# A change to a kernel

A Trainium2 kernel in raw Bass. Each change is traced through the code before it is run; then its result is given, and at the end why.

## The inputs

From the reference program:

~~~python
D_MODEL = 2048
BATCH = 1
SEQ = 256
DEPTH = 2
N_A_LAYERS = max(1, DEPTH // 2)
N_B_LAYERS = DEPTH - N_A_LAYERS
D_SGU = D_MODEL
SGU_CHUNK = 128
SGU_GROUPS = 16
SGU_GROUP_DIM = D_SGU // SGU_GROUPS
HEAD_DIM = 128
N_HEADS = D_MODEL // HEAD_DIM
MOBA_BLOCK = 256
MOBA_TOPK = 3
Q_CHUNK = 8
D_FF = -(-8 * D_MODEL // (3 * 256)) * 256
EPS = 1e-6
kernel_name = "yoco_sgu_moba_hybrid"
_drawn_inputs = setup_inputs
def setup_inputs(seed: int = 0) -> dict:
    key = jax.random.key(seed)
    ks = iter(jax.random.split(key, 32))
    f32 = jnp.float32
    nrm = lambda shape, scale: jax.random.normal(next(ks), shape, f32) * scale
    gain = lambda shape: 1.0 + 0.02 * jax.random.normal(next(ks), shape, f32)
    return {
        "x": jax.random.normal(next(ks), (BATCH, SEQ, D_MODEL), f32),
        "a_norm": gain((N_A_LAYERS, D_MODEL)),
        "a_w_in": nrm((N_A_LAYERS, D_MODEL, 2 * D_SGU), D_MODEL ** -0.5),
        "a_ln_g": gain((N_A_LAYERS, D_SGU)),
        "a_ln_b": nrm((N_A_LAYERS, D_SGU), 0.02),
        "a_w_s": nrm((N_A_LAYERS, SGU_GROUPS, SGU_CHUNK, SGU_CHUNK), SGU_CHUNK ** -0.5),
        "a_b_s": gain((N_A_LAYERS, SGU_GROUPS, SGU_CHUNK)),
        "a_w_out": nrm((N_A_LAYERS, D_SGU, D_MODEL), D_SGU ** -0.5),
        "kv_norm": gain((D_MODEL,)),
        "w_k": nrm((D_MODEL, D_MODEL), D_MODEL ** -0.5),
        "w_v": nrm((D_MODEL, D_MODEL), D_MODEL ** -0.5),
        "k_norm": gain((HEAD_DIM,)),
        "b_norm": gain((N_B_LAYERS, D_MODEL)),
        "b_w_q": nrm((N_B_LAYERS, D_MODEL, D_MODEL), D_MODEL ** -0.5),
        "b_q_norm": gain((N_B_LAYERS, HEAD_DIM)),
        "b_w_o": nrm((N_B_LAYERS, D_MODEL, D_MODEL), D_MODEL ** -0.5),
        "ffn_norm": gain((DEPTH, D_MODEL)),
        "ffn_w_gate": nrm((DEPTH, D_MODEL, D_FF), D_MODEL ** -0.5),
        "ffn_w_up": nrm((DEPTH, D_MODEL, D_FF), D_MODEL ** -0.5),
        "ffn_w_down": nrm((DEPTH, D_FF, D_MODEL), D_FF ** -0.5),
    }
def setup_inputs(seed=0):
    import zlib
    import numpy as np
    out = dict(_drawn_inputs(seed))
    spreads = {}
    factors = {'a_norm': 3.049,
     'a_ln_g': 7.11,
     'a_ln_b': 6.998,
     'a_b_s': 4.636,
     'kv_norm': 8.0,
     'k_norm': 8.0,
     'b_norm': 8.0,
     'b_q_norm': 8.0,
     'ffn_norm': 3.37}
    for name, (base, spread) in spreads.items():
        noise = np.random.default_rng([zlib.crc32(name.encode()), seed]).standard_normal(out[name].shape)
        drawn = base * np.exp(spread * noise) if base else spread * noise
        out[name] = __import__('jax').numpy.asarray(drawn.astype(out[name].dtype))
    for name, factor in factors.items():
        out[name] = (out[name] * factor).astype(out[name].dtype)
    return out
~~~

## The kernel

This version passes the check below. Parts that the changes do not touch are left out, as marked.

~~~python
from contextlib import ExitStack
import concourse.bass as bass
from concourse import mybir
F32 = mybir.dt.float32
F32R = mybir.dt.float32r
ACT = mybir.ActivationFunctionType
ALU = mybir.AluOpType
AX_X = mybir.AxisListType.X
P = 128
CH = 512
HG = 2
RAW = 4
RING = 4
# ... lines 14 to 18 left out
class Tally:
    def __init__(self, engine, sem):
        self.engine, self.sem = engine, sem
        self.base = self.n = self.per = 0
        self.i = None
    def inc(self, instruction):
        instruction.then_inc(self.sem, 1)
        self.n += 1
        return instruction
    def wait(self):
        count = self.base + self.n
        self.engine.wait_ge(self.sem, count if self.i is None else self.i * self.per + count)
    def enter(self, i, per, first=0):
        self.base, self.n = self.base + self.n - first * per, 0
# ... lines 33 to 36 left out
def yoco_kernel(nc, x, a_norm, a_w_in, a_ln_g, a_ln_b, a_w_s, a_b_s, a_w_out, kv_norm, w_k, w_v, k_norm,
                b_norm, b_w_q, b_q_norm, b_w_o, ffn_norm, ffn_w_gate, ffn_w_up, ffn_w_down, out):
    _, S, D = x.shape
    F = ffn_w_gate.shape[2]
    G = a_w_s.shape[1]
    TT = S // P
    KB = D // P
    FB = F // P
    NC = D // CH
    NF = F // CH
    HPC = CH // P
    assert TT == 2 and KB == 16 and NC == 4 and G == KB and HPC == 4 and k_norm.shape[0] == P
    assert a_w_s.shape[2] == P and FB % 4 == 0 and (2 * FB // HG) % RING == 0
    PHASES = [("v", NC, KB), ("u", NC, KB), ("wout", NC, KB), ("gu0", 2 * NF, KB), ("down0", NC, FB),
              ("qkv", 3 * NC, KB), ("wo", NC, KB), ("gu1", 2 * NF, KB), ("down1", NC, FB)]
    hg_before, slot_before = {}, {}
    hg, slots = 0, [0] * RAW
    for name, units, kb in PHASES:
        hg_before[name], slot_before[name] = hg, list(slots)
        hg += units * kb // HG
        per_body = (1 if kb == KB else 2) * kb // (2 * HG)
        for g in range(units * kb // (2 * HG)):
# ... lines 59 to 72 left out
    x_tiles = x[0, :, :].rearrange("(t p) n -> p t n", p=P)
    out_tiles = out[0, :, :].rearrange("(t p) n -> p t n", p=P)
    with ExitStack() as ctx:
        def sb(name, shape, dt, scope=ctx):
            return scope.enter_context(nc.sbuf_tensor(name, shape, dt))
        def sem(name):
            return ctx.enter_context(nc.semaphore(name))
        sb("edge_low", [P, (-FIRST % LINE) // 4], F32)
        raw = sb("raw", [P, RAW, 2 * HG, CH], F32)
        w_hi = sb("w_hi", [P, RING, HG, CH], F32R)
        w_lo = sb("w_lo", [P, RING, HG, CH], F32R)
        a_hi = sb("a_hi", [P, KB, S], F32R)
        a_lo = sb("a_lo", [P, KB, S], F32R)
        res = sb("res", [P, TT, D], F32)
        stage = sb("stage", [P, TT, CH], F32)
        ident = sb("ident", [P, P], F32)
        junk_b = sb("junk_b", [P, CH], mybir.dt.bfloat16)
        gains = sb("gains", [P, 6 * KB], F32)
        head_gain = sb("head_gain", [P, 2], F32)
# ... lines 92 to 103 left out
        A_NORM, KV_NORM, B_NORM, FFN0, FFN1, B_S = (n * KB for n in range(6))
        with ExitStack() as part:
            g_hi = sb("g_hi", [P, KB, S], F32R, part)
            g_lo = sb("g_lo", [P, KB, S], F32R, part)
# ... lines 108 to 111 left out
            u_nat = sb("u_nat", [P, TT, CH], F32, part)
        with ExitStack() as part:
            w_s_nat = sb("w_s_nat", [P, G, P], F32, part)
            junk_a = sb("junk_a", [P, D], F32, part)
            rows = sb("rows", [5 * KB, P], F32, part)
            a_row = sb("a_row", [KB, P], F32, part)
        with ExitStack() as part:
            h_hi = sb("h_hi", [P, FB, S], F32R, part)
            h_lo = sb("h_lo", [P, FB, S], F32R, part)
        with ExitStack() as part:
            o_hi = sb("o_hi", [P, KB, S], F32R, part)
            o_lo = sb("o_lo", [P, KB, S], F32R, part)
            val = sb("val", [P, TT, D], F32, part)
            k_nat = sb("k_nat", [P, TT, HPC, P], F32, part)
            q_nat = sb("q_nat", [P, TT, HPC, P], F32, part)
            kT = sb("kT", [P, HPC, S], F32, part)
            qT = sb("qT", [P, HPC, S], F32, part)
            sq_nat = sb("sq_nat", [P, TT, HPC, P], F32, part)
            mask = sb("mask", [P, 3, P], F32, part)
            score = sb("score", [P, 3, P], F32, part)
            prob = sb("prob", [P, 3, P], F32, part)
            probT = sb("probT", [P, 3, P], F32, part)
        acc = [[ctx.enter_context(nc.psum_tensor(f"acc{s}_{t}", [P, CH], F32)) for t in range(TT)] for s in range(3)]
        tr = [ctx.enter_context(nc.psum_tensor(f"tr{j}", [P, CH], F32)) for j in range(2)]
        x_banks = [tr, acc[2], acc[1], tr]
        raw_landed = [sem(f"raw_landed{s}") for s in range(RAW)]
        hi_split = sem("hi_split")
        lo_split = sem("lo_split")
        w_used = sem("w_used")
        staged = sem("staged")
        transposed = sem("transposed")
        lhs_hi = sem("lhs_hi")
        lhs_lo = sem("lhs_lo")
        res_saved = sem("res_saved")
        x_landed = [sem(f"x_landed{c}") for c in range(NC)]
# ... lines 147 to 152 stand in the diff
        sums_ready = sem("sums_ready")
        ms_ready = sem("ms_ready")
        rstd_ready = sem("rstd_ready")
        wsT_done, wsT_ready = sem("wsT_done"), sem("wsT_ready")
        v_ready, mv_ready, ln_rstd_ready, ln_done = sem("v_ready"), sem("mv_ready"), sem("ln_rstd_ready"), sem("ln_done")
        u_ready, mixed = sem("u_ready"), sem("mixed")
        silu_ready = sem("silu_ready")
        val_ready = sem("val_ready")
        kq_raw, kq_squared, kq_ss, kq_rs = sem("kq_raw"), sem("kq_squared"), sem("kq_ss"), sem("kq_rs")
        kq_normed, kq_transposed, kq_ready = sem("kq_normed"), sem("kq_transposed"), sem("kq_ready")
        scored, maxed, exped = sem("scored"), sem("maxed"), sem("exped")
        probT_done, probT_ready, pv_done, head_out = sem("probT_done"), sem("probT_ready"), sem("pv_done"), sem("head_out")
        pool_step, act_step, dve_step = sem("pool_step"), sem("act_step"), sem("dve_step")
        stored = sem("stored")
        block = ctx.enter_context(nc.Block())
        @block.sync
        def _(sp):
            def load(slot, src, prev_hg):
                if prev_hg is not None:
                    sp.wait_ge(lo_split, prev_hg)
                sp.dma_start(raw[:, slot, :, :], src).then_inc(raw_landed[slot], 16)
            def load_unit(w, col, hg0, after_down=False):
                for j in range(KB // 4):
                    back = 2 if after_down and j < 2 else 6
                    load(j, w[:, 4 * j:4 * j + 4, bass.ds(col, CH)], hg0 + 2 * j - back)
            sp.dma_start(a_row[:, :], a_norm[0, :].rearrange("(k p) -> k p", p=P)).then_inc(a_row_landed, 16)
# ... lines 179 to 186 stand in the diff
                load(j, w_in_v[:, 4 * j:4 * j + 4, 0:CH], None)
            with sp.Fori(1, NC) as i:
                load_unit(w_in_v, i * CH, i * 8)
            with sp.Fori(0, NC) as i:
                load_unit(w_in_u, i * CH, i * 8 + hg_before["u"])
            with sp.Fori(0, NC) as i:
                load_unit(w_out_k, i * CH, i * 8 + hg_before["wout"])
            def gate_up(layer):
                base = hg_before[f"gu{layer}"]
                with sp.Fori(0, NF) as i:
                    load_unit(w_gate_k[layer], i * CH, i * 16 + base)
                    load_unit(w_up_k[layer], i * CH, i * 16 + (base + 8))
            def down(layer):
                base = hg_before[f"down{layer}"]
                per = FB // 4
                for c0 in range(0, NC, 2):
                    for g in range(2 * per):
                        hg0 = base + c0 * FB // HG + 2 * g
# ... lines 205 to 207 left out
                        load(g % RAW, w_down_k[layer][:, k:k + 4, c * CH:(c + 1) * CH], hg0 - back)
# ... lines 209 to 214 left out
            with sp.Fori(1, NC) as i:
                load_unit(w_v_k, i * CH, i * 24 + base)
                load_unit(w_k_k, i * CH, i * 24 + (base + 8))
                load_unit(w_q_k, i * CH, i * 24 + (base + 16))
            for n, (c, g) in enumerate(WO_FIRST):
                load(n % RAW, w_o_k[:, 4 * g:4 * g + 4, c * CH:(c + 1) * CH], hg_before["wo"] + 2 * n - 6)
            with sp.Fori(2, NC) as i:
                load_unit(w_o_k, i * CH, i * 8 + hg_before["wo"])
            gate_up(1)
            down(1)
            for c in range(NC):
                sp.wait_ge(staged, batches["out"] + c + 1 - NC)
                sp.dma_start(out_tiles[:, :, c * CH:(c + 1) * CH], res[:, :, c * CH:(c + 1) * CH])\
                    .then_inc(stored, 16)
            sp.wait_ge(stored, 16 * NC)
        @block.gpsimd
        def _(pool):
            step = Tally(pool, pool_step)
            step.inc(nc.gpsimd.memset(ident[:, :], 0.0))
            step.inc(nc.gpsimd.memset(power[:, :], -0.5))
# ... lines 235 to 240 stand in the diff
                nc.gpsimd.tensor_tensor(dst, dst, power[:, 0:dst.shape[1]], ALU.pow).then_inc(done, 1)
            def norm(n):
                pool.wait_ge(ms_ready, n + 1)
                inverse_root(rstd[:, n, :], rstd[:, n, :], 1.0 / D, EPS, rstd_ready)
            norm(0)
            pool.dma_start(w_s_nat[:, :, :], a_w_s[0, :, :, :].rearrange("g t s -> t g s")).then_inc(ws_landed, 16)
            pool.dma_start(ln_gain[:, :], a_ln_g[0, :].partition_broadcast(P)).then_inc(ln_landed, 16)
            pool.dma_start(ln_bias[:, :], a_ln_b[0, :].partition_broadcast(P)).then_inc(ln_landed, 16)
            pool.wait_ge(ws_landed, 16)
            nc.gpsimd.affine_select(out=w_s_nat[:, :, :], in_=w_s_nat[:, :, :], compare_op=ALU.is_ge, fill=0.0,
                                    base=0, pattern=[[0, G], [-1, P]], channel_multiplier=1).then_inc(ws_masked, 1)
            pool.wait_ge(mv_ready, 1)
# ... lines 253 to 260 left out
            def head_norms(i):
                for n, (scale, eps) in enumerate(((1.0 / P, EPS), (1.0, EPS * P))):
                    pool.wait_ge(kq_ss, i * 2 + (n + 1))
                    src = head_ss[:, n, :, :].rearrange("p t h -> p (t h)")
                    dst = head_rs[:, n, :, :].rearrange("p t h -> p (t h)")
                    inverse_root(dst, src, scale, eps, kq_rs)
            for i in range(NC):
                head_norms(i)
            norm(3)
        @block.scalar
        def _(act):
            step = Tally(act, act_step)
            slot_n = list(slot_before["v"])
# ... lines 274 to 281 stand in the diff
                src = raw[:, raw_slot, (j % 2) * HG:(j % 2 + 1) * HG, :]
                dst = w_hi[:, j % RING, :, :]
                if gain is None:
                    nc.scalar.activation(dst, src, ACT.Copy).then_inc(hi_split, 1)
                    return
                for k in range(HG):
                    kb = HG * (j % (KB // HG)) + k
                    ins = nc.scalar.activation(dst[:, k, :], src[:, k, :], ACT.Copy,
                                               scale=gains[:, gain + kb:gain + kb + 1])
                ins.then_inc(hi_split, 1)
            def unit(m0, counts, hooks, j0=0, n=KB // HG, gain=None):
                for j in range(n):
# ... lines 294 to 302 left out
            def lhs_hi_part(b, hi, kb, gain=None, banks=tr):
                act.wait_ge(transposed, b + 1)
                for j in range(2):
                    if gain is None:
                        dst = hi[:, bass.ds(kb + 2 * j, 2), :].rearrange("p k s -> p (k s)")
                        ins = nc.scalar.activation(dst, banks[j][:, :], ACT.Copy)
                    else:
                        for k in range(2):
                            kk = kb + 2 * j + k
                            ins = nc.scalar.activation(hi[:, kk, :], banks[j][:, k * S:(k + 1) * S], ACT.Copy,
                                                       scale=gains[:, gain + kk:gain + kk + 1])
                ins.then_inc(lhs_hi, 1)
            def save_chunk(n, c, b):
                act.wait_ge(staged, b + 1 - NC)
                nc.scalar.activation(res[:, :, c * CH:(c + 1) * CH], stage[:, :, :], ACT.Copy)
                step.inc(nc.scalar.activation(junk_b[:, :], stage[:, 0, :], ACT.Square,
                                              accum_out=sums[:, n, 0, c:c + 1]))
# ... lines 320 to 343 stand in the diff
                act.wait_ge(w_used, hg_before["v"] + 8 * (c + 1))
                act.wait_ge(rstd_ready, 1)
                for t in range(TT):
                    ins = nc.scalar.activation(v_nat[:, t, c * CH:(c + 1) * CH], acc[c % 2][t][:, :],
                                               ACT.Gelu_apprx_tanh, scale=rstd[:, 0, t:t + 1])
                ins.then_inc(v_ready, 1)
            def x_squares(t):
                if t:
                    step.wait()
# ... lines 353 to 368 stand in the diff
                else:
                    hooks = {3: [lambda c=c: read_v(c - 1)]}
                unit(hg_before["v"] + 8 * c, landed(NC, n=c), hooks)
            advance(NC)
            def take_wsT():
                act.wait_ge(wsT_done, 1)
                for n, bank in enumerate((tr[0], tr[1], acc[2][0], acc[2][1])):
                    ins = nc.scalar.activation(w_sT[:, 4 * n:4 * n + 4, :].rearrange("p g s -> p (g s)"),
                                               bank[:, :], ACT.Copy)
                ins.then_inc(wsT_ready, 1)
            def read_u(c):
# ... lines 380 to 382 left out
                for t in range(TT):
                    ins = nc.scalar.activation(u_nat[:, t, :], acc[c % 2][t][:, :],
                                               ACT.Gelu_apprx_tanh, scale=rstd[:, 0, t:t + 1])
# ... lines 386 to 392 left out
            for c in range(NC):
                hooks = {3: [lambda c=c: save_chunk(1, c - 1, batches["x1"] + c - 1) if c else read_u(NC - 1)],
                         7: [lambda c=c: lhs_hi_part(batches["x1"] + c - 1, a_hi, HPC * (c - 1), FFN0) if c
# ... lines 396 to 398 left out
            def gate_up(layer, norm, last_save, last_lhs):
                base, b0 = hg_before[f"gu{layer}"], batches[f"h{layer}"]
                def read_gate(i):
# ... lines 402 to 404 left out
                    for t in range(TT):
                        ins = nc.scalar.activation(stage[:, t, :], acc[0][t][:, :], ACT.Silu,
                                                   scale=rstd[:, norm, t:t + 1])
                    ins.then_inc(silu_ready, 1)
                def body(i, first):
                    n = 0 if first else 2
                    gate_hooks = {3: [last_save] if first else [],
                                  7: [last_lhs] if first else
                                  [lambda: lhs_hi_part(i + (b0 - 1), h_hi, i * HPC - HPC)]}
                    ii = None if first else i
# ... lines 415 to 420 left out
            gate_up(0, 1, lambda: save_chunk(1, NC - 1, batches["x1"] + NC - 1),
                    lambda: lhs_hi_part(batches["x1"] + NC - 1, a_hi, HPC * (NC - 1), FFN0))
            def down(layer):
                base, b0 = hg_before[f"down{layer}"], batches["x2"]
                n = FB // HG
                for c in range(NC):
# ... lines 427 to 438 left out
                    elif layer == 0:
                        hooks = {3: [lambda c=c: save_chunk(2, c - 1, b0 + c - 1)],
                                 7: [lambda c=c: lhs_hi_part(b0 + c - 1, a_hi, HPC * (c - 1))]}
# ... lines 442 to 446 left out
            def read_val(i):
                act.wait_ge(w_used, i * 24 + (base + 8))
                act.wait_ge(rstd_ready, 3)
                for t in range(TT):
                    ins = nc.scalar.activation(val[:, t, bass.ds(i * CH, CH)], acc[0][t][:, :], ACT.Copy,
                                               scale=rstd[:, 2, t:t + 1])
                ins.then_inc(val_ready, 1)
            def read_kq(i, n):
                act.wait_ge(w_used, i * 24 + (base + 16 + 8 * n))
                dst = (k_nat, q_nat)[n]
                for t in range(TT):
                    ins = nc.scalar.activation(dst[:, t, :, :].rearrange("p h d -> p (h d)"), acc[1 + n][t][:, :],
                                               ACT.Copy, scale=rstd[:, 2, t:t + 1])
                ins.then_inc(kq_raw, 1)
                act.wait_ge(kq_raw, i * 2 + (n + 1))
                if n == 0:
                    if not isinstance(i, int):
# ... lines 464 to 469 left out
            def take_kqT(i, n):
                act.wait_ge(kq_transposed, i * 2 + (n + 1))
                dst = (kT, qT)[n]
                for j in range(2):
                    ins = nc.scalar.activation(dst[:, 2 * j:2 * j + 2, :].rearrange("p h s -> p (h s)"),
                                               tr[j][:, :], ACT.Copy, scale=head_gain[:, n:n + 1])
                ins.then_inc(kq_ready, 1)
            def exps(i, h):
                act.wait_ge(maxed, i * HPC + (h + 1))
                for t, (a, b) in enumerate(((0, 1), (1, 3))):
# ... lines 480 to 483 left out
            def take_probT(i, h):
                act.wait_ge(probT_done, i * HPC + (h + 1))
                nc.scalar.activation(probT[:, :, :].rearrange("p n s -> p (n s)"), tr[1][:, 0:3 * P], ACT.Copy)\
# ... lines 487 to 496 left out
            def qkv_body(i, first):
                ii = None if first else i
                hooks = {} if first else attention_hooks(i - 1)
                hooks[3] = [lambda: save_chunk(2, NC - 1, batches["x2"] + NC - 1)] if first else [lambda: read_kq(i - 1, 1)]
                if first:
                    hooks[7] = [lambda: lhs_hi_part(batches["x2"] + NC - 1, a_hi, HPC * (NC - 1))]
                    act.wait_ge(hgain_landed, 32)
                hooks[11] = [lambda: read_val(i)] + hooks.get(11, [])
                hooks[19] = hooks.get(19, []) + [lambda: read_kq(i, 0)]
                for n, gain in enumerate((KV_NORM, KV_NORM, B_NORM)):
# ... lines 507 to 518 left out
            unit(hg_before["wo"], [16 * (slot_n[n % RAW] + n // RAW + 1) for n in range(len(WO_FIRST))], hooks, n=16)
            def x3(c):
                return [lambda: save_chunk(3, c, batches["x3"] + c)]
            def x3_hi(c):
                return [lambda: lhs_hi_part(batches["x3"] + c, a_hi, HPC * c, FFN1)]
            unit(hg_before["wo"] + 16, landed(NC, n=2), {1: x3(0), 7: x3_hi(0) + x3(1)})
            unit(hg_before["wo"] + 24, landed(NC, n=3), {3: x3_hi(1) + x3(2), 7: x3_hi(2)})
            advance(NC)
            gate_up(1, 3, lambda: save_chunk(3, NC - 1, batches["x3"] + NC - 1),
                    lambda: lhs_hi_part(batches["x3"] + NC - 1, a_hi, HPC * (NC - 1), FFN1))
            down(1)
        @block.vector
# ... lines 531 to 536 stand in the diff
                if gain is None:
                    nc.vector.tensor_tensor(lo, src, hi, ALU.subtract).then_inc(lo_split, 1)
                    return
                for k in range(HG):
                    kb = HG * (j % (KB // HG)) + k
                    ins = nc.vector.scalar_tensor_tensor(
                        out=lo[:, k, :], in0=src[:, k, :], scalar=gains[:, gain + kb:gain + kb + 1],
                        in1=hi[:, k, :], op0=ALU.mult, op1=ALU.subtract)
                ins.then_inc(lo_split, 1)
            def unit(m0, hooks, j0=0, n=KB // HG, gain=None):
                for j in range(n):
                    split(m0 + j, j0 + j, gain)
                    for work in hooks.get(j, ()):
                        work()
            def lhs_lo_part(b, hi, lo, kb, gain=None, banks=tr):
                dve.wait_ge(lhs_hi, b + 1)
                for j in range(2):
                    if gain is None:
                        h = hi[:, bass.ds(kb + 2 * j, 2), :].rearrange("p k s -> p (k s)").bitcast(F32)
                        dst = lo[:, bass.ds(kb + 2 * j, 2), :].rearrange("p k s -> p (k s)")
                        ins = nc.vector.tensor_tensor(dst, banks[j][:, :], h, ALU.subtract)
                    else:
                        for k in range(2):
                            kk = kb + 2 * j + k
                            ins = nc.vector.scalar_tensor_tensor(
                                out=lo[:, kk, :], in0=banks[j][:, k * S:(k + 1) * S],
                                scalar=gains[:, gain + kk:gain + kk + 1], in1=hi[:, kk, :].bitcast(F32),
                                op0=ALU.mult, op1=ALU.subtract)
                ins.then_inc(lhs_lo, 1)
            def add_residual(phase, n_hg, c, b, saved, in_place=False, done=None):
# ... lines 567 to 571 left out
                for t in range(TT):
                    old = res[:, t, c * CH:(c + 1) * CH]
                    ins = nc.vector.tensor_tensor(old if in_place else stage[:, t, :], acc[c % 2][t][:, :], old,
# ... lines 575 to 580 left out
            def x_lo_part(c):
                lhs_lo_part(c, a_hi, a_lo, HPC * c, A_NORM, x_banks[c])
# ... lines 583 to 585 left out
            def v_stats(c):
                dve.wait_ge(v_ready, c + 1)
                for t in range(TT):
                    step.inc(nc.vector.bn_stats(ln_stats[:, t, c, :], v_nat[:, t, c * CH:(c + 1) * CH]))
# ... lines 590 to 594 left out
            def layer_norm(c):
                dve.wait_ge(ln_rstd_ready, 1)
                dve.wait_ge(ln_landed, 32)
                part = slice(c * CH, (c + 1) * CH)
                for t in range(TT):
                    step.inc(nc.vector.tensor_scalar(v_nat[:, t, part], v_nat[:, t, part], ln_mv[:, t, 0:1],
                                                     ln_rstd[:, t:t + 1], ALU.subtract, ALU.mult))
                step.wait()
                for t in range(TT):
                    step.inc(nc.vector.tensor_tensor(v_nat[:, t, part], v_nat[:, t, part], ln_gain[:, part], ALU.mult))
                step.wait()
                for t in range(TT):
                    ins = nc.vector.tensor_tensor(v_nat[:, t, part], v_nat[:, t, part], ln_bias[:, part], ALU.add)
                ins.then_inc(ln_done, 1)
            def gate(c):
                dve.wait_ge(mixed, c + 1)
                dve.wait_ge(u_ready, c + 1)
                dve.wait_ge(transposed, batches["gated"] + c)
                for t in range(TT):
                    for g in range(HPC):
                        cols = slice(g * P, (g + 1) * P)
                        col = B_S + HPC * c + g
                        ins = nc.vector.scalar_tensor_tensor(
# ... lines 618 to 637 stand in the diff
                    hooks = {5: [lambda c=c: v_stats(c - 1)]}
                unit(hg_before["v"] + 8 * c, hooks)
            dve.wait_ge(gains_ready, 2)
            for c in range(NC):
                if c == 0:
                    hooks = {5: [lambda: v_stats(NC - 1)], 7: [lambda: layer_norm(0)]}
                else:
                    hooks = {5: [lambda c=c: layer_norm(c)],
                             7: [lambda c=c: gate(c - 1),
                                 lambda c=c: lhs_lo_part(batches["gated"] + c - 1, g_hi, g_lo, HPC * (c - 1))]}
                unit(hg_before["u"] + 8 * c, hooks)
            for c in range(NC):
# ... lines 650 to 652 left out
                else:
                    hooks = {3: [lambda c=c: add_residual("wout", 8, c - 1, batches["x1"] + c - 1, c - 1)],
                             7: [lambda c=c: lhs_lo_part(batches["x1"] + c - 1, a_hi, a_lo, HPC * (c - 1), FFN0)]}
                unit(hg_before["wout"] + 8 * c, hooks)
            def gate_up(layer, norm, first_hooks):
                base, b0 = hg_before[f"gu{layer}"], batches[f"h{layer}"]
                def hidden(i, u_end):
                    dve.wait_ge(w_used, u_end)
                    dve.wait_ge(silu_ready, i + (NF * layer + 1))
                    for t in range(TT):
                        ins = nc.vector.scalar_tensor_tensor(
                            out=stage[:, t, :], in0=acc[1][t][:, :], scalar=rstd[:, norm, t:t + 1],
                            in1=stage[:, t, :], op0=ALU.mult, op1=ALU.mult)
                    ins.then_inc(staged, 1)
                def body(i, first):
                    hooks = first_hooks if first else {
# ... lines 669 to 676 left out
            def down(layer, hidden):
                base = hg_before[f"down{layer}"]
                n = FB // HG
                for c in range(NC):
# ... lines 681 to 684 left out
                    elif layer == 0:
                        hooks = {3: [lambda c=c: add_residual("down0", n, c - 1, batches["x2"] + c - 1, NC + c - 1)],
                                 7: [lambda c=c: lhs_lo_part(batches["x2"] + c - 1, a_hi, a_lo, HPC * (c - 1))]}
# ... lines 688 to 690 left out
            hidden = gate_up(0, 1, {
                3: [lambda: add_residual("wout", 8, NC - 1, batches["x1"] + NC - 1, NC - 1)],
                7: [lambda: total_squares(1, NC),
                    lambda: lhs_lo_part(batches["x1"] + NC - 1, a_hi, a_lo, HPC * (NC - 1), FFN0)]})
# ... lines 695 to 700 left out
            def norm_heads(i, n):
# ... lines 702 to 704 left out
                nc.vector.tensor_tensor(nat, nat, rs, ALU.mult).then_inc(kq_normed, 1)
            def maxima(i, h):
                dve.wait_ge(scored, i * HPC + (h + 1))
                step.inc(nc.vector.tensor_tensor(score[:, :, :].rearrange("p n s -> p (n s)"), tr[0][:, 0:3 * P],
                                                 mask[:, :, :].rearrange("p n s -> p (n s)"), ALU.add))
                step.wait()
                for t, (a, b) in enumerate(((0, 1), (1, 3))):
# ... lines 712 to 714 left out
            def head_output(i, h):
# ... lines 716 to 722 left out
                for t in range(TT):
                    ins = nc.vector.tensor_scalar(stage[:, t, h * P:(h + 1) * P], tr[1][:, t * P:(t + 1) * P],
                                                  row_inv[:, t:t + 1], None, ALU.mult)
# ... lines 726 to 736 left out
            def qkv_body(i, first):
                if first:
                    hooks = {3: [lambda: add_residual("down0", FB // HG, NC - 1, last_x2, 2 * NC - 1)],
                             7: [lambda: total_squares(2, 2 * NC),
                                 lambda: lhs_lo_part(last_x2, a_hi, a_lo, HPC * (NC - 1))]}
# ... lines 742 to 745 left out
                for n, gain in enumerate((KV_NORM, KV_NORM, B_NORM)):
# ... lines 747 to 750 left out
            with dve.Fori(1, NC) as i:
                step.enter(i, 2 * HPC, first=1)
# ... lines 753 to 762 left out
                done = 14 if c == 0 else None
                return [lambda: add_residual("wo", 8, c, batches["x3"] + c, 2 * NC + c, done=done)]
            def x3_lo(c):
                return [lambda: lhs_lo_part(batches["x3"] + c, a_hi, a_lo, HPC * c, FFN1)]
            unit(hg_before["wo"] + 16, {1: x3(0), 7: x3_lo(0) + x3(1)})
            unit(hg_before["wo"] + 24, {3: x3_lo(1) + x3(2), 7: x3_lo(2)})
            hidden = gate_up(1, 3, {
                3: [lambda: add_residual("wo", 8, NC - 1, batches["x3"] + NC - 1, 3 * NC - 1)],
                7: [lambda: total_squares(3, 3 * NC),
                    lambda: lhs_lo_part(batches["x3"] + NC - 1, a_hi, a_lo, HPC * (NC - 1), FFN1)]})
            down(1, hidden)
            add_residual("down1", FB // HG, NC - 1, 0, 0, in_place=True)
# ... lines 775 to 783 stand in the diff
                                         start=kb == 0, stop=False)
                        nc.tensor.matmul(acc[s][t][:, :], hi[:, kb, tok], w_lo[:, slot, k, :],
                                         start=False, stop=False)
                        ins = nc.tensor.matmul(acc[s][t][:, :], lo[:, kb, tok], w_hi[:, slot, k, :],
                                               start=False, stop=kb == HG * n - 1)
                ins.then_inc(w_used, 1)
            def unit(m0, hi, lo, s, hooks={}, lhs_waits={}, j0=0, n=KB // HG):
                for j in range(n):
                    if j in lhs_waits:
                        pe.wait_ge(lhs_lo, lhs_waits[j])
                    half_group(m0 + j, hi, lo, s, j, (j0 + j) % RING, n)
                    for work in hooks.get(j, ()):
                        work()
            def transpose_batch(b, src=None, banks=tr):
                if src is None:
                    pe.wait_ge(staged, b + 1 - NC)
                    pe.wait_ge(lhs_lo, b)
                for j in range(2):
                    for k in range(2):
                        for t in range(TT):
                            blk = slice((2 * j + k) * P, (2 * j + k + 1) * P)
                            from_ = stage[:, t, blk] if src is None else src[:, t, blk]
                            ins = nc.tensor.transpose(banks[j][:, k * S + t * P:k * S + (t + 1) * P], from_, ident[:, :])
                ins.then_inc(transposed, 1)
            pe.wait_ge(ident_ready, 1)
            for n in range(4):
# ... lines 810 to 816 stand in the diff
                if c == NC - 1:
                    pe.wait_ge(lhs_lo, 1)
                transpose_batch(c, res[:, :, c * CH:(c + 1) * CH], x_banks[c])
            def other_rows():
# ... lines 821 to 839 stand in the diff
                for s in range(2):
                    pe.wait_ge(v_ready, i * 2 + (s - 1))
                    unit(i * 16 + (hg_before["v"] + 8 * s), a_hi, a_lo, s)
            pe.wait_ge(ws_masked, 1)
            pe.wait_ge(gains_ready, 2)
            for n, bank in enumerate((tr[0], tr[1], acc[2][0], acc[2][1])):
                for g in range(4):
                    ins = nc.tensor.transpose(bank[:, g * P:(g + 1) * P], w_s_nat[:, 4 * n + g, :], ident[:, :])
            ins.then_inc(wsT_done, 1)
            def mix(c):
                pe.wait_ge(ln_done, c + 1)
                if c == 0:
                    pe.wait_ge(wsT_ready, 1)
                pe.wait_ge(lhs_lo, batches["gated"] + c)
                for t in range(TT):
                    for g in range(HPC):
                        gg = HPC * c + g
                        ins = nc.tensor.matmul(tr[t][:, g * P:(g + 1) * P], w_sT[:, gg, :],
# ... lines 858 to 861 left out
            for c in range(NC):
# ... lines 863 to 866 left out
                unit(hg_before["u"] + 8 * c, a_hi, a_lo, c % 2, gated_hooks(c - 1) if c else {})
# ... lines 868 to 877 left out
            def gate_up(layer):
                base, b0 = hg_before[f"gu{layer}"], batches[f"h{layer}"]
                with pe.Fori(0, NF) as i:
                    pe.wait_ge(staged, i + (b0 - 1 - NC))
                    unit(i * 16 + base, a_hi, a_lo, 0, {3: [lambda: transpose_batch(i + (b0 - 1))]}, {0: b0 - 1, 6: b0})
                    pe.wait_ge(staged, i + (b0 - NC))
                    unit(i * 16 + (base + 8), a_hi, a_lo, 1)
                    pe.wait_ge(silu_ready, i + (NF * layer + 1))
            def down(layer):
                base, n = hg_before[f"down{layer}"], FB // HG
# ... lines 888 to 899 left out
            def transpose_heads(i, n):
                pe.wait_ge(kq_normed, i * 2 + (n + 1))
                if n == 0:
                    pe.wait_ge(lhs_lo, i + batches["o"])
# ... lines 904 to 906 left out
                for h in range(HPC):
                    for t in range(TT):
                        at = h % 2 * S + t * P
                        ins = nc.tensor.transpose(tr[h // 2][:, at:at + P], nat[:, t, h, :], ident[:, :])
                ins.then_inc(kq_transposed, 1)
            def scores(i, h):
# ... lines 913 to 916 left out
                nc.tensor.matmul(tr[0][:, 0:P], qT[:, h, 0:P], kT[:, h, 0:P], start=True, stop=True)
                nc.tensor.matmul(tr[0][:, P:3 * P], qT[:, h, P:2 * P], kT[:, h, 0:2 * P],
                                 start=True, stop=True).then_inc(scored, 1)
            def transpose_probs(i, h):
# ... lines 921 to 923 left out
                for n in range(3):
                    ins = nc.tensor.transpose(tr[1][:, n * P:(n + 1) * P], prob[:, n, :], ident[:, :])
                ins.then_inc(probT_done, 1)
            def values(i, h):
# ... lines 928 to 930 left out
                v = [val[:, t, bass.ds(i * CH + h * P, P)] for t in range(TT)]
                nc.tensor.matmul(tr[1][:, 0:P], probT[:, 0, :], v[0], start=True, stop=True)
                nc.tensor.matmul(tr[1][:, P:2 * P], probT[:, 1, :], v[0], start=True, stop=False)
                nc.tensor.matmul(tr[1][:, P:2 * P], probT[:, 2, :], v[1], start=False, stop=True).then_inc(pv_done, 1)
# ... lines 935 to 943 left out
            def qkv_body(i, hooks, lhs_waits):
                for n in range(3):
                    if not isinstance(i, int):
# ... lines 947 to 950 left out
                    elif n < 2:
                        pe.wait_ge(staged, batches["x2"] + 3 + n - NC)
                    unit(i * 24 + (base + 8 * n), a_hi, a_lo, n,
# ... lines 954 to 965 left out
            pe.wait_ge(lhs_lo, batches["o"] + g)
            pe.wait_ge(val_ready, NC)
            pe.wait_ge(kq_raw, 2 * NC - 1)
            for n, (c, kg) in enumerate(WO_FIRST):
                if kg == 3 and c == 0:
                    pe.wait_ge(lhs_lo, batches["o"] + NC)
                for j in range(2):
                    half_group(hg_before["wo"] + 2 * n + j, o_hi, o_lo, c, 2 * kg + j, (2 * n + j) % RING, KB // HG)
# ... lines 974 to 983 left out
_INS = ["x", "a_norm", "a_w_in", "a_ln_g", "a_ln_b", "a_w_s", "a_b_s", "a_w_out", "kv_norm", "w_k", "w_v", "k_norm",
        "b_norm", "b_w_q", "b_q_norm", "b_w_o", "ffn_norm", "ffn_w_gate", "ffn_w_up", "ffn_w_down"]
# ... lines 986 to 1001 left out
~~~

## The check

Each version is built for the chip and then run in the instruction-level simulator with its race detector on. The run must end, and the outputs must be finite and agree with the reference within bounds. A version can fail by a data race, a semaphore race, a deadlock, NaN or inf, wrong values, a read of memory that it has not written, or a refusal by the build. The simulator fills memory that was never written with NaN and refuses most reads of bytes that still belong to an earlier tile.

## Change 1, to the kernel above

~~~diff
--- before.py
+++ after.py
@@ -147,6 +147,7 @@
         rows_landed, ws_landed, ln_landed = sem("rows_landed"), sem("ws_landed"), sem("ln_landed")
         a_row_landed, first_landed = sem("a_row_landed"), sem("first_landed")
         x0_transposed, x0_hi, x0_lo = sem("x0_transposed"), sem("x0_hi"), sem("x0_lo")
+        first_hi, first_lo, x0_landed = sem("first_hi"), sem("first_lo"), sem("x0_landed")
         hgain_landed = sem("hgain_landed")
         ident_ready, mask_ready, ws_masked = sem("ident_ready"), sem("mask_ready"), sem("ws_masked")
         rows_transposed, gains_ready = sem("rows_transposed"), sem("gains_ready")
@@ -179,8 +180,10 @@
             def load_x(c):
                 sp.dma_start(res[:, :, c * CH:(c + 1) * CH], x_tiles[:, :, c * CH:(c + 1) * CH])\
                     .then_inc(x_landed[c], 16)
-            load_x(0)
+            half = slice(0, CH // 2), slice(CH // 2, CH)
+            sp.dma_start(res[:, :, half[0]], x_tiles[:, :, half[0]]).then_inc(x0_landed, 16)
             sp.dma_start(raw[:, 0, 0:HG, :], w_in_v[:, 0:HG, 0:CH]).then_inc(first_landed, 16)
+            sp.dma_start(res[:, :, half[1]], x_tiles[:, :, half[1]]).then_inc(x_landed[0], 16)
             sp.dma_start(raw[:, 0, HG:2 * HG, :], w_in_v[:, HG:2 * HG, 0:CH]).then_inc(raw_landed[0], 16)
             for j in range(1, NC):
                 load_x(j)
@@ -235,6 +238,11 @@
             step.wait()
             nc.gpsimd.affine_select(out=ident[:, :], in_=ident[:, :], compare_op=ALU.not_equal, fill=1.0,
                                     base=0, pattern=[[-1, P]], channel_multiplier=1).then_inc(ident_ready, 1)
+            for n, v in enumerate((kv_norm, b_norm[0, :], ffn_norm[0, :], ffn_norm[1, :])):
+                pool.dma_start(rows[n * KB:(n + 1) * KB, :], v.rearrange("(k p) -> k p", p=P)).then_inc(rows_landed, 16)
+            pool.dma_start(rows[4 * KB:5 * KB, :], a_b_s[0, :, :]).then_inc(rows_landed, 16)
+            pool.dma_start(head_gain[:, 0:1], k_norm.rearrange("(p a) -> p a", a=1)).then_inc(hgain_landed, 16)
+            pool.dma_start(head_gain[:, 1:2], b_q_norm[0, :].rearrange("(p a) -> p a", a=1)).then_inc(hgain_landed, 16)
             def inverse_root(dst, src, scale, eps, done):
                 step.inc(nc.gpsimd.tensor_scalar(dst, src, scale, eps, ALU.mult, ALU.add))
                 step.wait()
@@ -274,8 +282,9 @@
             def split(m, j, slot_count=None, gain=None):
                 raw_slot = j // 2 % RAW
                 if isinstance(m, int) and m == 0:
-                    act.wait_ge(first_landed, 16)
-                elif j % 2 == 0 or isinstance(m, int) and m == 1:
+                    first_split()
+                    return
+                if j % 2 == 0 or isinstance(m, int) and m == 1:
                     act.wait_ge(raw_landed[raw_slot], slot_count)
                 if not (isinstance(m, int) and m < RING):
                     act.wait_ge(w_used, m - (RING - 1))
@@ -320,24 +329,27 @@
                 step.wait()
                 nc.scalar.activation(junk_b[:, :], stage[:, 1, :], ACT.Square,
                                      accum_out=sums[:, n, 1, c:c + 1]).then_inc(res_saved, 1)
-            for n, v in enumerate((kv_norm, b_norm[0, :], ffn_norm[0, :], ffn_norm[1, :])):
-                act.dma_start(rows[n * KB:(n + 1) * KB, :], v.rearrange("(k p) -> k p", p=P)).then_inc(rows_landed, 16)
-            act.dma_start(rows[4 * KB:5 * KB, :], a_b_s[0, :, :]).then_inc(rows_landed, 16)
-            act.dma_start(head_gain[:, 0:1], k_norm.rearrange("(p a) -> p a", a=1)).then_inc(hgain_landed, 16)
-            act.dma_start(head_gain[:, 1:2], b_q_norm[0, :].rearrange("(p a) -> p a", a=1)).then_inc(hgain_landed, 16)
             act.wait_ge(rows_transposed, 1)
             nc.scalar.activation(gains[:, 0:KB], acc[0][0][:, 0:KB], ACT.Copy).then_inc(gains_ready, 1)
             act.wait_ge(gains_ready, 1)
             def other_gains():
                 act.wait_ge(rows_transposed, 2)
                 nc.scalar.activation(gains[:, KB:6 * KB], acc[2][0][:, 0:5 * KB], ACT.Copy).then_inc(gains_ready, 1)
-            def x0_hi_half(j):
-                act.wait_ge(x0_transposed if j == 0 else transposed, 1)
-                for k in range(2):
-                    kk = 2 * j + k
-                    ins = nc.scalar.activation(a_hi[:, kk, :], x_banks[0][j][:, k * S:(k + 1) * S], ACT.Copy,
-                                               scale=gains[:, A_NORM + kk:A_NORM + kk + 1])
-                ins.then_inc(x0_hi if j == 0 else lhs_hi, 1)
+            def x0_hi_row(kk):
+                act.wait_ge(x0_transposed if kk < 2 else transposed, 1)
+                ins = nc.scalar.activation(a_hi[:, kk, :], x_banks[0][kk // 2][:, kk % 2 * S:(kk % 2 + 1) * S], ACT.Copy,
+                                           scale=gains[:, A_NORM + kk:A_NORM + kk + 1])
+                if kk < 2:
+                    ins.then_inc(x0_hi, 1)
+                elif kk == HPC - 1:
+                    ins.then_inc(lhs_hi, 1)
+            def first_split():
+                for k in range(HG):
+                    x0_hi_row(k)
+                    if k == 0:
+                        act.wait_ge(first_landed, 16)
+                    nc.scalar.activation(w_hi[:, 0, k, :], raw[:, 0, k, :], ACT.Copy)\
+                        .then_inc(first_hi if k < HG - 1 else hi_split, 1)
             def x_hi_part(c):
                 lhs_hi_part(c, a_hi, HPC * c, A_NORM, x_banks[c])
             def read_v(c):
@@ -353,16 +365,16 @@
                 else:
                     for c in range(NC):
                         act.wait_ge(x_landed[c], 16)
+                    act.wait_ge(x0_landed, 16)
                 ins = nc.scalar.activation(junk_a[:, :], res[:, t, :], ACT.Square, accum_out=sums[:, 0, t, 0:1])
                 if t < TT - 1:
                     step.inc(ins)
                 else:
                     ins.then_inc(sums_ready, 1)
-            x0_hi_half(0)
             for c in range(NC):
                 if c == 0:
-                    hooks = {0: [lambda: x0_hi_half(1)], 1: [lambda: x_hi_part(1)], 3: [lambda: x_hi_part(2)],
-                             5: [lambda: x_hi_part(3)]}
+                    hooks = {0: [lambda: x0_hi_row(2), lambda: x0_hi_row(3)], 2: [lambda: x_hi_part(1)],
+                             3: [lambda: x_hi_part(2)], 5: [lambda: x_hi_part(3)]}
                 elif c == 1:
                     hooks = {0: [lambda: x_squares(0)], 2: [lambda: x_squares(1)], 4: [lambda: read_v(0)],
                              6: [other_gains]}
@@ -531,6 +543,9 @@
         def _(dve):
             step = Tally(dve, dve_step)
             def split(m, j, gain=None):
+                if isinstance(m, int) and m == 0:
+                    first_split()
+                    return
                 dve.wait_ge(hi_split, m + 1)
                 src = raw[:, j // 2 % RAW, (j % 2) * HG:(j % 2 + 1) * HG, :]
                 hi, lo = w_hi[:, j % RING, :, :].bitcast(F32), w_lo[:, j % RING, :, :]
@@ -618,20 +633,26 @@
                             out=stage[:, t, cols], in0=tr[t][:, cols], scalar=gains[:, col:col + 1],
                             in1=u_nat[:, t, cols], op0=ALU.add, op1=ALU.mult)
                 ins.then_inc(staged, 1)
-            def x0_lo_half(j):
-                dve.wait_ge(x0_hi if j == 0 else lhs_hi, 1)
-                for k in range(2):
-                    kk = 2 * j + k
-                    ins = nc.vector.scalar_tensor_tensor(
-                        out=a_lo[:, kk, :], in0=x_banks[0][j][:, k * S:(k + 1) * S],
-                        scalar=gains[:, A_NORM + kk:A_NORM + kk + 1], in1=a_hi[:, kk, :].bitcast(F32),
-                        op0=ALU.mult, op1=ALU.subtract)
-                ins.then_inc(x0_lo if j == 0 else lhs_lo, 1)
-            x0_lo_half(0)
+            def x0_lo_row(kk):
+                dve.wait_ge(x0_hi if kk < 2 else lhs_hi, kk + 1 if kk < 2 else 1)
+                ins = nc.vector.scalar_tensor_tensor(
+                    out=a_lo[:, kk, :], in0=x_banks[0][kk // 2][:, kk % 2 * S:(kk % 2 + 1) * S],
+                    scalar=gains[:, A_NORM + kk:A_NORM + kk + 1], in1=a_hi[:, kk, :].bitcast(F32),
+                    op0=ALU.mult, op1=ALU.subtract)
+                if kk < 2:
+                    ins.then_inc(x0_lo, 1)
+                elif kk == HPC - 1:
+                    ins.then_inc(lhs_lo, 1)
+            def first_split():
+                for k in range(HG):
+                    x0_lo_row(k)
+                    dve.wait_ge(first_hi if k < HG - 1 else hi_split, 1)
+                    nc.vector.tensor_tensor(w_lo[:, 0, k, :], raw[:, 0, k, :], w_hi[:, 0, k, :].bitcast(F32),
+                                            ALU.subtract).then_inc(first_lo if k < HG - 1 else lo_split, 1)
             for c in range(NC):
                 if c == 0:
-                    hooks = {0: [lambda: x0_lo_half(1)], 1: [lambda: x_lo_part(1)], 3: [lambda: x_lo_part(2)],
-                             5: [lambda: x_lo_part(3)]}
+                    hooks = {0: [lambda: x0_lo_row(2), lambda: x0_lo_row(3)], 2: [lambda: x_lo_part(1)],
+                             3: [lambda: x_lo_part(2)], 5: [lambda: x_lo_part(3)]}
                 elif c == 1:
                     hooks = {3: [x_squares], 6: [lambda: v_stats(0)]}
                 else:
@@ -775,9 +796,14 @@
         @block.tensor
         def _(pe):
             def half_group(m, hi, lo, s, j, slot, n):
-                pe.wait_ge(lo_split, m + 1)
+                first = isinstance(m, int) and m == 0
+                if not first:
+                    pe.wait_ge(lo_split, m + 1)
                 for k in range(HG):
                     kb = HG * j + k
+                    if first:
+                        pe.wait_ge(x0_lo, k + 1)
+                        pe.wait_ge(first_lo if k < HG - 1 else lo_split, 1)
                     for t in range(TT):
                         tok = slice(t * P, (t + 1) * P)
                         nc.tensor.matmul(acc[s][t][:, :], hi[:, kb, tok], w_hi[:, slot, k, :],
@@ -810,7 +836,7 @@
                 nc.tensor.matmul(acc[0][1][:, 0:P], ident[:, :], ident[:, :], start=True, stop=True)
             pe.wait_ge(a_row_landed, 16)
             nc.tensor.transpose(acc[0][0][:, 0:KB], a_row[:, :], ident[0:KB, 0:KB]).then_inc(rows_transposed, 1)
-            for n in range(6):
+            for n in range(3):
                 nc.tensor.matmul(acc[0][1][:, 0:P], ident[:, :], ident[:, :], start=True, stop=True)
             def transpose_x(c):
                 pe.wait_ge(x_landed[c], 16)
@@ -821,19 +847,16 @@
                 pe.wait_ge(rows_landed, 5 * 16)
                 nc.tensor.transpose(acc[2][0][:, 0:5 * KB], rows[:, :], ident[0:5 * KB, 0:5 * KB])\
                     .then_inc(rows_transposed, 1)
-            pe.wait_ge(x_landed[0], 16)
             for j in range(2):
+                pe.wait_ge(x0_landed if j == 0 else x_landed[0], 16)
                 for k in range(2):
                     for t in range(TT):
                         ins = nc.tensor.transpose(x_banks[0][j][:, k * S + t * P:k * S + (t + 1) * P],
                                                   res[:, t, (2 * j + k) * P:(2 * j + k + 1) * P], ident[:, :])
                 ins.then_inc(x0_transposed if j == 0 else transposed, 1)
-            for n in range(4):
-                nc.tensor.matmul(acc[0][1][:, 0:P], ident[:, :], ident[:, :], start=True, stop=True)
             pe.wait_ge(gains_ready, 1)
-            pe.wait_ge(x0_lo, 1)
             unit(hg_before["v"], a_hi, a_lo, 0,
-                 {0: [lambda: transpose_x(1)], 2: [lambda: transpose_x(2)], 4: [lambda: transpose_x(3)]},
+                 {0: [lambda: transpose_x(1)], 1: [lambda: transpose_x(2)], 3: [lambda: transpose_x(3)]},
                  {1: 1, 2: 2, 4: 3, 6: 4})
             unit(hg_before["v"] + 8, a_hi, a_lo, 1, {1: [other_rows]})
             with pe.Fori(1, NC // 2) as i:
~~~

### Trace

Step 1. Hunks in order.
- Semaphores: adds `first_hi`, `first_lo`, `x0_landed`.
- SP: `load_x(0)` becomes two half-chunk loads into `res`, on `x0_landed` and `x_landed[0]`, around the `first_landed` load of `raw` slot 0.
- Pool: takes over five `rows` DMAs and two `head_gain` DMAs.
- ACT `split`: m == 0 calls `first_split()`.
- ACT: those DMAs leave; `x0_hi_half` becomes `x0_hi_row`; `first_split` interleaves rows 0, 1 with `w_hi` rows 0, 1.
- ACT: `x_squares` waits `x0_landed`; hooks move (`x_hi_part(1)` from 1 to 2).
- DVE: `split`, `x0_lo_row`, `first_split` and the hooks mirror ACT.
- PE: per-k waits for m == 0; 3 instead of 6 warm matmuls and 4 more removed; chunk-0 transposes wait per half; `transpose_x(2)`, `(3)` move to hooks 1 and 3.

Step 2. Input loads. Half 0 is columns 0..255, which PE's j=0 transposes read (blocks 0, 1) after `x0_landed >= 16`. Half 1 is columns 256..511, read by j=1 after `x_landed[0] >= 16`. Each semaphore gets one DMA of 16. `x_squares(0)` reads all 2048 columns after every `x_landed[c]` plus `x0_landed`; `x_squares(1)` follows in the same queue. `transpose_x(c)` is hooked only for c = 1..3. Every printed reader is covered.

Step 3. Moved DMAs. `rows` rows 0..79 get five DMAs of 16, so 80 in all; PE waits `rows_landed, 5 * 16`, the full total. `head_gain` gets 32, and ACT waits `hgain_landed, 32`. Waiting for the full sum satisfies the DMA page's warning about a shared semaphore. The copies are plain, fp32 to fp32, and may be issued from Pool. No earlier printed access to `rows` needs ordering. This closes.

Step 4. Weight half-group 0. ACT writes `w_hi[:,0,0]` after `first_landed >= 16` and raises `first_hi` to 1, then writes `w_hi[:,0,1]` and raises `hi_split` to 1. DVE waits `first_hi >= 1` for k=0 and `hi_split >= 1` for k=1, and raises `first_lo` to 1 and `lo_split` to 1. PE waits `first_lo >= 1`, then `lo_split >= 1`. Half-group 1 still expects `hi_split >= 2` and `lo_split >= 2`, and m == 1 still waits on `raw_landed[0]`. Totals are unchanged, and later loops with a register m fail the `isinstance` test. The skipped `w_used` wait was already skipped for m < RING.

Step 5. Left operand rows. ACT raises `x0_hi` to 1 after row 0 and 2 after row 1. DVE row kk waits `kk + 1`, so 1 then 2, and raises `x0_lo` to 1, 2. PE waits `k + 1`. Rows 2 and 3: ACT waits `transposed >= 1`, and row 3 raises `lhs_hi` to 1; DVE rows 2 and 3 both wait for 1, and row 3 raises `lhs_lo` to 1. Row 2 has no increment, but ACT and VectorE queues are strict FIFO and the increment fires at completion of row 3. PE's j=1 uses kb 2 and 3 after `lhs_lo >= 1`. `gains` reach DVE through ACT's `gains_ready` wait and then `x0_hi`. Values are right.

Step 6. Can the shifted hooks deadlock? PE: half-group 0, x(1), wait `lhs_lo` 1, half-group 1, x(2), wait 2, half-groups 2 and 3, x(3), wait 3, half-groups 4 and 5, wait 4.
- ACT splits 1 and 2 need only raw data; `x_hi_part(1)` needs `transposed` 2, from hook 0.
- `x_hi_part(2)`, after split 3, needs 3, from PE hook 1.
- Splits 4 and 5 need `w_used` 1 and 2; `x_hi_part(3)` needs 4, from PE hook 3.
- DVE follows: `lhs_lo` 2 after its split 2, 3 after split 3, 4 after split 5.
Each wait is met by earlier work; no cycle.

Step 7. PSUM banks for the later transposes. `x_banks` is `[tr, acc[2], acc[1], tr]`. x(2) writes `acc[1]` while unit 0 accumulates in `acc[0]`; unit 1 writes `acc[1]` only after PE's `lhs_lo >= 4`. x(3) writes `tr` after `lhs_lo >= 1`, which DVE's row 3 raises after its reads of `tr`, and `lhs_hi` precedes that. ACT reading `acc[1]` for `x_hi_part(2)` meets DVE reading `acc[2]`: separate banks.

Step 8. Now the row split inside `tr[0]`. The old half read all of `tr[0]` on ACT before its increment of `x0_hi`; then DVE read `tr[0]` while ACT moved to `tr[1]`. The new order on ACT is:
- row 0: reads `tr[0][:, 0:256]`, raises `x0_hi` to 1;
- `wait first_landed`, copy of `w_hi` row 0;
- row 1: waits `x0_transposed >= 1` (already met), reads `tr[0][:, 256:512]`.
DVE's row 0 waits `x0_hi >= 1` and reads `tr[0][:, 0:256]`. Does anything order DVE's row 0 against ACT's row 1? ACT between them waits only on `x0_transposed` and the DMA semaphore `first_landed`. No ACT wait names `x0_lo` or `first_lo`. DVE row 0 needs only `x0_hi` at 1, so nothing holds it until ACT's row 1 ends either. The pair is unordered.

Step 9. Is that a fault, both being reads of different columns? `tr[0]` is [P, 512] fp32, 2 KiB per partition: one bank, and both engines cover all four quadrants. The Trainium skill's PSUM page says ScalarE-read against VectorE-read in one bank and quadrant collides, disjoint columns included, with a hardware error and mostly wrong data. So the pair needs an ordering that the code lacks.

Step 10. How likely is overlap in time? After row 0 ACT has a 512-element copy from SBUF before row 1, on the order of 600 ns, while DVE's row 0 is 256 elements from PSUM. If DVE is already waiting, it probably ends before ACT's row 1. A test by actual overlap might stay silent; a test by ordering sees the pair. Rows 1 to 3 are free of this: DVE row 1 follows `x0_hi` 2, when ACT next reads `tr[1]`, and DVE rows 2 and 3 follow `lhs_hi`.

Step 11. PE's removed warm matmuls carried no waits. The `gains_ready` wait still precedes overwriting `acc[0][0]`, and the removed `x0_lo` wait is replaced per k. Three added semaphores leave no visible pressure on 256.

Step 12. Weighing. Counts, values and progress all hold. One fault stands: DVE's row 0 and ACT's row 1 reading bank `tr[0]` with nothing between them. It is possible rather than certain on every schedule, and is reported only if the detector counts read against read in a bank. The forecast is a PSUM bank conflict reported as a data race, with a substantial chance of passing.

Verdict before the run: it fails with a data race (chance of passing: 44 in 100).

### Result

The version failed with a data race.

~~~text
PsumBankConflict: PSUM bank conflict (core 0): DVE READ(tr0) and the earlier Activation READ(tr0) both use PSUM bank 6, partitions 0-31, and nothing orders them: the earlier instruction is Activation instruction #4 and engine DVE is only synchronized with Activation instructions through #2.
Prior Instruction I-731 : ACT Activation wait:S[x0_transposed]>=1 out=[dt.float32r@a_hi_set+256:[[4096, 128], [1, 256]]] in=[dt.float32@tr0_set+256:[[512, 128], [1, 256]], 0, dt.float32@gains_set+1:[[96, 128], [1, 1]], 0] func=ActivationFunctionType.Copy  update:S[x0_hi]++1
Current Instruction I-2390 : DVE TensorScalarPtr wait:S[x0_hi]>=1 out=[dt.float32r@a_lo_set:[[4096, 128], [1, 256]]] in=[dt.float32@tr0_set:[[512, 128], [1, 256]], dt.float32@gains_set:[[96, 128], [1, 1]], dt.float32@a_hi_set:[[4096, 128], [1, 256]]] op0=AluOpType.mult reverse0=False op1=AluOpType.subtract reverse1=False apply_transpose=False is_tensor_scalar_addr=False is_scalar_tensor_tensor=True is_tensor_tensor_scan=False negate_second_output=False  update:S[x0_lo]++1
~~~

## Trying a fix

Steps 8 and 9 found this: I-731 is ACT's row 1 (#4, `tr0_set+256`), I-2390 is DVE's row 0, and DVE knows ACT only through #2. The repair makes ACT wait for `x0_lo` before row 1; other printed rows are already ordered.

~~~diff
--- before.py
+++ after.py
@@ -346,4 +346,6 @@
             def first_split():
                 for k in range(HG):
+                    if k:
+                        act.wait_ge(x0_lo, k)
                     x0_hi_row(k)
                     if k == 0:
~~~

ACT's row 1 now follows DVE's row 0, and DVE's row 1 still follows `x0_hi` 2, so every pair of reads in `tr[0]` is ordered. DVE's row 0 needs only `x0_hi` 1, raised before the new wait, so no cycle forms. The second `x0_lo` increment comes after the wait through `x0_hi` 2. Counts and space stay the same. The remaining risk is a second fault in the moved hooks or in left-out lines, which the first message hid. Chance of passing: 88 in 100.

The patched version passed the check.

The run confirms that ordering ScalarE's row 1 after VectorE's row 0 clears the report; the patched version was not run on a chip. The patch cures the fault. It gives up the chance for ScalarE's row 1 to run beside VectorE's row 0, and keeps the early start of row 0. Making `x0_lo_row(0)` wait for `x0_hi` at 2 would also order the pair, but would lose that start.

## Why change 1 failed

The deciding rule is in the message and in the Trainium skill's PSUM page alike: two engines may not use one bank and quadrant unordered, reads and disjoint columns included. Before the change, `x0_hi_half(0)` raised `x0_hi` only after both rows, and ScalarE's next PSUM read was in `tr[1]`.

On a chip an overlap raises an error and mostly returns wrong data; whether these two reads overlap there is unclear (not run), because the weight copy separates them.

The trace in hindsight. Steps 8 and 9 decided it and hold: the unordered pair, then the bank rule that makes two reads a conflict. Recounted: a bank is 512 fp32, or 2 KiB; the weight copy takes 186 + 0.833 × 512, about 612 ns, so step 10's "on the order of 600 ns" holds. The result settles the doubt left in steps 10 and 12: the check goes by ordering, not by measured overlap, and counts a read against a read. The patched version passed, so no second fault in the moved hooks was hidden from the check. Step 6 relies on the order of split and hook in ScalarE's `unit`, most of whose body is left out (lines 294 to 302).

To carry over. When one completion increment is split into finer ones so that a second engine starts earlier, check whether any access of the first engine that is no longer ordered against the second engine's falls in the same PSUM bank and quadrant; two unordered reads of different columns conflict as well.
